# A change to a kernel

A Trainium2 kernel in Tile. Each change is traced through the code before it is run; then its result is given, and at the end why.

## The inputs

From the reference program:

~~~python
D_MODEL = 1024
BATCH = 1
SEQ = 1024
DEPTH = 1
CONV_CH = D_MODEL
CONV_WIDTH = 31
N_HEADS = 16
HEAD_DIM = 64
ATTN_DIM = N_HEADS * HEAD_DIM
DILATION_GROUPS = ((128, 1), (512, 4), (2048, 16))
ATTN_BLOCK = 128
D_FF = 2816
FFN_CONV_WIDTH = 3
EPS = 1e-6
SPLITS = (2 * CONV_CH, 2 * CONV_CH + ATTN_DIM, 2 * CONV_CH + 2 * ATTN_DIM, 2 * CONV_CH + 3 * ATTN_DIM)
IN_COLS = 2 * CONV_CH + 3 * ATTN_DIM + 2 * D_MODEL
kernel_name = "hybrid_conformer_conv_dilated_attn_block"
_drawn_inputs = setup_inputs
def setup_inputs(seed: int = 0) -> dict:
    key = jax.random.key(seed)
    ks = jax.random.split(key, 18)
    f32 = jnp.float32
    def nrm(k, shape, scale):
        return jax.random.normal(k, shape, f32) * scale
    return {
        'x': nrm(ks[0], (BATCH, SEQ, D_MODEL), 1.0),
        'norm1_g': 1.0 + nrm(ks[1], (DEPTH, D_MODEL), 0.1),
        'w_in': nrm(ks[2], (DEPTH, D_MODEL, IN_COLS), D_MODEL ** -0.5),
        'gate_b': nrm(ks[3], (DEPTH, 2 * D_MODEL), 0.02),
        'conv_w': nrm(ks[4], (DEPTH, CONV_WIDTH, CONV_CH), CONV_WIDTH ** -0.5),
        'conv_b': nrm(ks[5], (DEPTH, CONV_CH), 0.02),
        'conv_norm_g': 1.0 + nrm(ks[6], (DEPTH, CONV_CH), 0.1),
        'w_conv_out': nrm(ks[7], (DEPTH, CONV_CH, D_MODEL), CONV_CH ** -0.5),
        'q_norm_g': 1.0 + nrm(ks[8], (DEPTH, HEAD_DIM), 0.1),
        'k_norm_g': 1.0 + nrm(ks[9], (DEPTH, HEAD_DIM), 0.1),
        'w_attn_out': nrm(ks[10], (DEPTH, ATTN_DIM, D_MODEL), ATTN_DIM ** -0.5),
        'w_out': nrm(ks[11], (DEPTH, D_MODEL, D_MODEL), D_MODEL ** -0.5),
        'norm2_g': 1.0 + nrm(ks[12], (DEPTH, D_MODEL), 0.1),
        'w_up': nrm(ks[13], (DEPTH, D_MODEL, 2 * D_FF), D_MODEL ** -0.5),
        'ffn_conv_w': nrm(ks[14], (DEPTH, FFN_CONV_WIDTH, 2 * D_FF), FFN_CONV_WIDTH ** -0.5),
        'ffn_conv_b': nrm(ks[15], (DEPTH, 2 * D_FF), 0.02),
        'w_down': nrm(ks[16], (DEPTH, D_FF, D_MODEL), D_FF ** -0.5),
    }
def setup_inputs(seed=0):
    import zlib
    import numpy as np
    out = dict(_drawn_inputs(seed))
    spreads = {}
    factors = {'gate_b': 8.0, 'conv_b': 4.126, 'q_norm_g': 4.121, 'k_norm_g': 3.58, 'ffn_conv_b': 4.043}
    for name, (base, spread) in spreads.items():
        noise = np.random.default_rng([zlib.crc32(name.encode()), seed]).standard_normal(out[name].shape)
        drawn = base * np.exp(spread * noise) if base else spread * noise
        out[name] = __import__('jax').numpy.asarray(drawn.astype(out[name].dtype))
    for name, factor in factors.items():
        out[name] = (out[name] * factor).astype(out[name].dtype)
    return out
~~~

## The kernel

This version passes the check below. Parts that the changes do not touch are left out, as marked.

~~~python
from collections import deque
from contextlib import ExitStack
import numpy as np
import concourse.bass as bass
import concourse.bacc as bacc
import concourse.tile as tile
from concourse import mybir
from concourse.bass_utils import run_bass_kernel_spmd
from concourse.masks import make_identity
from concourse._compat import with_exitstack
F32 = mybir.dt.float32
F32R = mybir.dt.float32r
# ... lines 13 to 17 left out
P = 128
# ... lines 19 to 54 left out
GATES_AT = (2, 4)
# ... lines 56 to 70 left out
def block_kernel(ctx: ExitStack, tc: tile.TileContext, x, xT, x0, g2, pack, mask,
# ... lines 72 to 75 left out
    wp = ctx.enter_context(tc.tile_pool(name="wp", bufs=1))
# ... lines 77 to 99 left out
        hi = wp.tile([P, 1024], F32R, tag="whi", bufs=4, name=f"hi_{name}")[:, : src.shape[1]]
        lo = wp.tile([P, 1024], F32R, tag="wlo", bufs=4, name=f"lo_{name}")[:, : src.shape[1]]
        split(hi, lo, src)
        return hi, lo
    def wpiece(src, name, raw=None):
        raw = stage(src, name) if raw is None else raw
# ... lines 106 to 192 left out
            hi = wp.tile([P, 1024], F32R, tag="whi", bufs=4, name=f"hi_{name}")
            lo = wp.tile([P, 1024], F32R, tag="wlo", bufs=4, name=f"lo_{name}")
# ... lines 195 to 301 left out
    if True:
# ... lines 303 to 335 left out
        for tt in range(4, 8):
# ... lines 337 to 339 left out
        for tt in range(2):
# ... lines 341 to 372 left out
        def high(half, k, scale=None):
            kw = {} if scale is None else {"scale": scale}
# ... lines 375 to 389 left out
        wfirst = [[wp.tile([P, 1024], F32R, tag=t, bufs=4, name=f"{t}_gv{n}") for n in range(4)] for t in ("whi", "wlo")]
# ... lines 391 to 671 left out
        def sums(n):
            v, g = raws[n][0], raws[n][1]
            s = raws[n][2] = wp.tile([P, 1024], F32, tag="raw", bufs=4, name=f"gs_{n}")
            (v0, v1), (g0, g1), (s0, s1) = ((t[:, 0:512], t[:, 512:]) for t in (v, g, s))
            tt_(s0, g0, g1, add)
            tt_(s1, s0, v0, sub)
            tt_(g0, v0, g0, sub)
            tt_(v1, v1, s1, sub)
# ... lines 680 to 856 left out
        slots = [[wp.tile([P, 1024], F32R, tag=f"w{a}", bufs=4, name=f"qkv_{a}{i}") for a in ("hi", "lo")]
                 for i in range(4)]
        slots.append([p1a.tile([P, 1024], F32R, name=f"qkv_{a}4") for a in ("hi", "lo")])
# ... lines 860 to 898 left out
        def value_raw(chunk, half, to, at=(0, 1)):
# ... lines 900 to 1061 left out
    if True:
# ... lines 1063 to 1236 left out
        slots = [(h, half, n) for h in range(H) for half in range(2) for n in range(4)]
        pts = {}
        late, done = [], None
        for tag, n, dt, bufs in (("pf", 512, F32, 2), ("p7", 512, F32, 2), ("p6", 384, F32, 2), ("p45", 512, F32, 2),
                                 ("p3", 512, F32, 2), ("p2", 384, F32, 2), ("p1", 256, F32, 2), ("p0", 128, F32, 2),
                                 ("st", 8, F32, 4), ("ph", 512, F32R, 3), ("pl", 512, F32R, 3), ("ot", 512, F32, 2)):
            laid[tag] = ready2(tag, [P, n], dt, bufs, f"{tag}_first")
        ENG = mybir.EngineType
        with tc.manual_schedule(engines={ENG.Activation, ENG.DVE, ENG.PE, ENG.Pool}):
            apart = lambda at: at % 8 in APART or not 0 <= at < len(slots)
            pend, at_ = [], []
            tied.update((f"gt{c}", spilled[i]) for c, i in zip(LATE, BEHIND_SPILL))
            for i, number in GATE_PIECES:
                with tc.issue_after(v_highs[i].ins), tc.issue_after(v_lows[i].ins):
                    if not number:
                        fill(1)
                    for _ in range(number):
                        one_piece()
            for at in range(len(slots) + BACK + 1):
                count[2] += 1
                cur = slots[at] if at < len(slots) else None
                front, behind = (FRONT[at % 8], BEHIND[at % 8] + (START[at] if at < BACK else 0)) if cur else TAIL
                new = []
                if cur is not None:
                    h, half, n = cur
                    place = at % 8
                    if place == 4:
                        statistics(h)
                    if at == FIRST_VALUES:
                        with tc.issue_after(queued[0].ins):
                            values(0)
                    elif place == VALUES and h:
                        values(h)
                    if place == 1 and 0 < h < H - 1:
                        tiles[h + 1] = head(h + 1)
                    at_[:] = [at]
                    new = score(h, tiles[h], SCORES[half][n])
                for unit in late:
                    share(*unit)
                if len(pieces) > 2 and apart(at):
                    piece_high(2)
                fill(front)
                for n, soon in enumerate(COPIES):
                    if at == 0 or cur is not None and at > 1 and (at - soon) % 8 == 0 and at - soon < len(slots):
                        by_residue((at - soon) // 8 if at else 0, n)
                if at == BACK + 1:
                    compare(0)
                flips = []
                if BACK <= at < len(slots) + BACK:
                    fh, fhalf, fn = slots[at - BACK]
                    if FLIPS[fhalf][fn]:
                        flips.append(flip(fh, fhalf, FLIPS[fhalf][fn]))
                pend.append(flips)
                while len(pend) > (DEEP if at < len(slots) + NEAR_END else 1):
                    for w in pend.pop(0):
                        done = weigh(*w) or done
                late = []
                if done is not None:
                    result(*done)
                    done = None
                for ago, ready in ((BACK - 3, combine), (BACK - 4, compare)):
                    if BACK <= at - ago < len(slots) and slots[at - ago][1:] == (1, 0):
                        ready(slots[at - ago][0])
                if at == BACK + 1:
                    combine(0)
                for unit in new:
                    powers(*unit)
                if cur is not None and half == 0:
                    late = new
                for ago, n0, send in ((2, 0, far_out), (1, 3, near_to_far), (READ, 0, far_to_near)):
                    if 0 <= at - ago < len(slots) and slots[at - ago][1:] == (1, n0):
                        send(slots[at - ago][0])
                if at == len(slots):
                    p2_cm.__exit__(None, None, None)
                    keep_cm.__exit__(None, None, None)
                    hb2.append(ctx.enter_context(tc.tile_pool(name="hb2a", bufs=1, reuse_waits="tile")))
                    oT = [[hb2[0].tile([P, KT, 512], F32R, tag=f"hb{a}0", name=f"oT{a}0")] for a in range(2)]
                    heads = [o_fetch(0, k) for k in range(0, KT - 2, 2)]
                if at - len(slots) in (4, 5, 8, 9, 10, 11, 12):
                    o_step(heads if at - len(slots) != 9 else [])
                if at == len(slots) + BACK - 4:
                    heads.append(o_fetch(0, KT - 2))
                if at == len(slots) + BACK - 1:
                    ao_raws = [stage(w_ao[c], f"ao{c}") for c in range(2)]
                    for k in (0, 2):
                        o_raws[1, k] = o_raw(1, k)
# ... lines 1323 to 1329 stand in the diff
                if apart(at + 1):
                    piece_high(2)
            for _ in gates:
                piece_low()
                piece_high()
                o_step(heads)
    p2b_cm.__exit__(None, None, None)
    psH_cm.__exit__(None, None, None)
    hb2.append(ctx.enter_context(tc.tile_pool(name="hb2b", bufs=1, reuse_waits="tile")))
    def hb2_tile(shape, dt, tag, name):
        return hb2[int(tag[3])].tile(shape, dt, tag=tag, name=name)
    pR_cm = tc.tile_pool(name="ph3r", bufs=1, side="right", reuse_waits="tile")
    pR = pR_cm.__enter__()
    p3e_cm = tc.tile_pool(name="ph3e", bufs=1, reuse_waits="tile")
    p3e = p3e_cm.__enter__()
    sub, add = ALU.subtract, ALU.add
    tt_ = lambda o, a, b, op: dve.tensor_tensor(out=o, in0=a, in1=b, op=op)
    if True:
        for a in range(2):
            oT[a].append(hb2_tile([P, KT, 512], F32R, f"hb{a}1", f"oT{a}1"))
        with tc.issue_after(settled_o[3].ins):
            ao_first += [wpiece(w_ao[c], f"ao{c}", ao_raws[1] if c == 1 else None) for c in range(1, 4)]
        gated = {}
        r1, r2 = (pR.tile([P, 4, 512], F32, name=f"m_r{i}") for i in range(2))
        fs, fh = p3e.tile([P, 1024], F32, name="form_s"), p3e.tile([P, 1024], F32R, name="form_h")
        def gate_pair(c, half):
            cs = slice(half * 512, half * 512 + 512)
            gg = p3e.tile([P, 2, 512], F32, tag="e", bufs=3, name=f"gg_{c}_{half}")
            gb, ya = gated[c, half] = gg[:, 0], gg[:, 1]
            sp.dma_start(gb, dgate[8 + c][:, cs])
            gated["last"] = sp.dma_start(ya, dya[c][:, cs])
            with tc.issue_after((read_out[H - 1, 1] if c or half else highs[-2]).ins):
                act.activation(gb, gb, AF.Sigmoid, bias=pk[:, C_GB + 8 + c : C_GB + 9 + c])
        for k in range(0, KT, 2):
            if k == KT - 2:
                gate_pair(0, 0)
            later = [o_fetch(1, k)]
            for _ in range(3):
                o_step(later)
        tok = {n: hb1.tile([P, 2, 4, 512], F32R, tag=f"hb{t}", name=f"m_{n}")
               for n, t in (("a11", "00"), ("s3", "01"), ("a12", "10"), ("a22", "11"))}
        def halves(n, k, src):
            split(tok[n][:, 0, k], tok[n][:, 1, k], src)
        def merge(c, w, half):
            if (c, half) not in gated:
                gate_pair(c, half)
            gb, ya = gated.pop((c, half))
            yp = bank_ps(f"yb_{c}_{half}")
            for _ in gemm_half(yp, w, oT, half):
                pass
            k = c % 4
            a, b = r1[:, k], r2[:, k]
            tt_(gb, yp, gb, ALU.mult)
            if c < 4 and not half:
                tt_(b, ya, gb, add)
                halves("a11", k, b)
            elif c < 4:
                tt_(a, ya, gb, add)
                tt_(b, b, a, sub)
                halves("s3", k, b)
            elif half:
                tt_(ya, ya, gb, add)
                halves("a22", k, ya)
                tt_(a, a, ya, add)
                tt_(b, ya, b, sub)
            else:
                tt_(ya, ya, gb, add)
                halves("a12", k, ya)
                halves("s1", k, a)
                halves("s2", k, b)
                tt_(b, ya, b, sub)
        def forms_ahead(f, v, g, s, h):
            l, r = HALVES
            high = lambda o, a: act.activation(o, a, AF.Copy)
            low = lambda o, a, hi: tt_(o, a, hi.bitcast(F32), sub)
            def send(i, *ts):
                for j, t in enumerate(ts):
                    sp.dma_start(dform[f][i + j].bitcast(F32), t.bitcast(F32) if t is h else t)
            if f:
                high(h, v)
# ... lines 1410 to 1429 left out
            send(2, h, g)
            yield
            high(h[:, l], v[:, r])
            yield
            low(h[:, r], v[:, r], h[:, l])
            send(4, h)
        def wo_raw(k, j, i):
            return stage(w_o[j, :, 4 * k + 2 * i : 4 * k + 2 * i + 2, :].rearrange("p a b -> p (a b)"), f"wo{k}{j}_{i}")
        two = lambda t: t.rearrange("p (a b) -> p a b", a=2)
        def wo_split(src, name):
            return [two(t) for t in wsplit(src, name)]
        for half in range(2):
            for c in range(4):
                merge(c, ao_first[c], half)
        ws = [wpiece(w_ao[c], f"ao{c}") for c in range(4, 8)]
        raw = [stage(w_up[f], f"fv{f}") for f in (0, FT, 2)]
        for c in range(4, 8):
            merge(c, ws[c - 4], 1)
            if c == 5:
                for _ in forms_ahead(0, raw[0], raw[1], fs, fh):
                    pass
        for n in ("s1", "s2"):
            tok[n] = hb2_tile([P, 2, 4, 512], F32R, "hb01" if n == "s1" else "hb11", f"m_{n}")
        for _ in forms_ahead(2, raw[2], None, None, fh):
            pass
        b21 = [wo_raw(1, 0, i) for i in range(2)]
        b11 = [wo_raw(0, 0, i) for i in range(2)]
        wof = {n: [] for n in ("b11", "b21")}
        for c in range(4, 8):
            merge(c, ws[c - 4], 0)
            n, src = (("b11", b11), ("b21", b21))[c // 6]
            if c == 5:
                wof[n] = [wo_split(src[i], f"{n}_{i}") for i in range(2)]
        wof["b21"] = [wo_split(b21[i], f"b21_{i}") for i in range(2)]
        tok["s4"] = hb2_tile([P, 2, 4, 512], F32R, "hb10", "m_s4")
        p3e_cm.__exit__(None, None, None)
        p3_cm = tc.tile_pool(name="ph3", bufs=1, reuse_waits="tile")
        p3 = p3_cm.__enter__()
        psW_cm = tc.tile_pool(name="psW", bufs=1, space=PSUM, reuse_waits="tile")
        psW = psW_cm.__enter__()
        ss2 = p3.tile([P, 8, 2], F32, name="ss2")
        junk = p3.tile([P, 512], F32, name="junk")
        rows = {}
        def row(t, pl):
            rows[t] = pl.tile([P, 2, 512], F32, name=f"x2_{t}")
            for j in (0, 1):
                sp.dma_start(rows[t][:, j], x[t * P : (t + 1) * P, j * 512 : j * 512 + 512])
        for t in range(5):
            row(t, p3)
        banks_a = [psW.tile([P, 512], F32, name=f"wa_{t}") for t in range(4)]
        banks_b = {}
        def transpose_raw(src, tt):
            th, c0 = tt // 4, (tt % 4) * P
            wide = big_ps(f"tq_{tt}") if tt < 6 else None
            for kh in range(2):
                ps = bank_ps(f"tq_{tt}_{kh}") if wide is None else wide[:, kh * 512 : kh * 512 + 512]
                for j in range(4):
                    pe.transpose(ps[:, j * P : (j + 1) * P], src[kh][:, j * P : (j + 1) * P], ident)
                if wide is None:
                    act.activation(raws[th][:, kh, :, c0 : c0 + P], ps.rearrange("p (a b) -> p a b", a=4), AF.Copy)
            if wide is not None:
                act.activation(raws[th][:, :, :, c0 : c0 + P], wide.rearrange("p (k a b) -> p k a b", k=2, a=4), AF.Copy)
        def left_high(c, kh):
            q = cols[c]
            act.activation(lefts[kh][:, 0, :, q], raws[0][:, kh, :, q], AF.Copy)
        def left_low(c, kh):
            q = cols[c]
            tt_(lefts[kh][:, 1, :, q], raws[0][:, kh, :, q], lefts[kh][:, 0, :, q].bitcast(F32), sub)
        def block(o, n, t, w, start, stop):
            ts = slice(t % 4 * P, t % 4 * P + P)
            th, tl = tok[n][:, 0], tok[n][:, 1]
            for k in range(4):
                wh, wl = (v[:, k % 2] for v in wof[w][k // 2])
                pe.matmul(o, th[:, k, ts], wh, start=start and k == 0, stop=False, skip_group_check=not start)
                pe.matmul(o, th[:, k, ts], wl, start=False, stop=False, skip_group_check=not start)
                end = pe.matmul(o, tl[:, k, ts], wh, start=False, stop=stop and k == 3, skip_group_check=not start)
            return end
        def add_row(t, j, ps, spare=None):
            tt_(rows[t][:, j], ps, rows[t][:, j], add)
            if spare is not None:
                sp.dma_start(dx2[t][:, j * 512 : j * 512 + 512], rows[t][:, j])
                act.activation(spare, rows[t][:, j], AF.Square, accum_out=ss2[:, t, j : j + 1])
        def wo_rstd(tt):
            s1 = p3.tile([P, 2], F32, tag="s1", bufs=2, name=f"s1_{tt}")
            dve.tensor_tensor(out=s1[:, 0:1], in0=ss2[:, tt, 0:1], in1=ss2[:, tt, 1:2], op=ALU.add)
            rstd_of(s1[:, 1:2], s1[:, 0:1], D, s1[:, 0:1])
            return s1
        def wo_scaled(tt, s1):
            r = rows[tt]
            z = cst.tile([P, 512], F32, tag="f2", bufs=2, name=f"z_{tt}")
            new = int(tt < 4)
            for j, o in ((1 - new, r[:, 1 - new]), (new, z)):
                dve.scalar_tensor_tensor(out=o, in0=r[:, j], scalar=s1[:, 1:2], in1=gb2[:, j * 512 : j * 512 + 512],
                                         op0=ALU.mult, op1=ALU.mult)
            return (r[:, 0], z) if new else (z, r[:, 1])
        def up_weights(f):
            v = stage(w_up[f], f"uv{f}")
            return v, wsplit(v, f"uv{f}")
        def up_half(o, w, i):
            product(o, four(w[0])[:, 4 * i : 4 * i + 4], four(w[1])[:, 4 * i : 4 * i + 4], *left[i], True)
        def up_first(f, w):
            xz = big_ps(f"xz_{f}")
            for i in range(2):
                up_half(xz[:, i * 512 : i * 512 + 512], w, i)
            return xz
        def up_sums(f, v):
            g = stage(w_up[FT + f], f"ug{f}")
            s = wp.tile([P, 1024], F32, tag="raw", bufs=4, name=f"s12_{f}")
            a11, a12, a21, a22 = v[:, 0:512], v[:, 512:], g[:, 0:512], g[:, 512:]
            s1, s2 = s[:, 0:512], s[:, 512:]
            dve.tensor_tensor(out=s1, in0=a21, in1=a22, op=ALU.add)
            dve.tensor_tensor(out=s2, in0=s1, in1=a11, op=ALU.subtract)
            sw = wsplit(s, f"s12_{f}")
            dve.tensor_tensor(out=a21, in0=a11, in1=a21, op=ALU.subtract)
            gw = wsplit(g, f"s3g_{f}")
            dve.tensor_tensor(out=a12, in0=a12, in1=s2, op=ALU.subtract)
            return [four(t) for t in sw], [four(t) for t in gw], a12
        def fetched(f, i, name):
            hi = wp.tile([P, 1024], F32R, tag="whi", bufs=4, name=f"hi_{name}{f}")
            lo = wp.tile([P, 1024], F32R, tag="wlo", bufs=4, name=f"lo_{name}{f}")
            fetch(hi, dform[f][i])
            fetch(lo, dform[f][i + 1])
            return hi, lo
        def fetched4(f):
            hi = wp.tile([P, 1024], F32R, tag="whi", bufs=4, name=f"hi_s4_{f}")[:, 0:512]
            lo = wp.tile([P, 1024], F32R, tag="wlo", bufs=4, name=f"lo_s4_{f}")[:, 0:512]
            fetch(hi, dform[f][4][:, 0:512])
            fetch(lo, dform[f][4][:, 512:])
            return hi, lo
        cols = (slice(0, 256), slice(256, 512))
        sub, add = ALU.subtract, ALU.add
        def high(n, src, q):
            act.activation(blocks[n][:, 0, :, q], src, AF.Copy)
        def low(n, src, q):
            dve.tensor_tensor(out=blocks[n][:, 1, :, q], in0=src, in1=blocks[n][:, 0, :, q].bitcast(F32), op=sub)
        ENG = mybir.EngineType
        with tc.manual_schedule(engines={ENG.Activation, ENG.DVE, ENG.PE}):
            wsum = hb2_tile([P, 4, 1024], F32, "hb00", "wsum")
            b12 = [wo_raw(0, 1, i) for i in range(2)]
            b22 = [wo_raw(1, 1, i) for i in range(2)]
            t1, t2 = [wsum[:, i] for i in range(2)], [wsum[:, 2 + i] for i in range(2)]
            half_w = {}
            def w_part(n, i, src):
                hi, lo = (wp.tile([P, 1024], F32R, tag=f"w{a}", bufs=4, name=f"{a}_{n}_{i}") for a in ("hi", "lo"))
                act.activation(hi, src, AF.Copy)
                tt_(lo, src, hi.bitcast(F32), sub)
                wof.setdefault(n, []).append([two(hi), two(lo)])
            def s4_part(i):
                q = slice(2 * i, 2 * i + 2)
                split(tok["s4"][:, 0, q], tok["s4"][:, 1, q], r2[:, q])
            for m in range(20):
                p, t = divmod(m, 4)
                if p == 0:
                    block(banks_a[t], "a11", t, "b11", True, True)
                elif p == 1:
                    banks_b[t] = bank_ps(f"wb_{t}")
                    block(banks_b[t], "a12", t, "b21", True, True)
                else:
                    block(banks_a[t], ("s2", "s1", "s4")[p - 2], t, ("t2", "t1", "b22")[p - 2], False, True)
                q, u = divmod(m - 1, 4)
                if q == 0:
                    add_row(u, 0, banks_a[u])
                elif q == 1:
                    add_row(u, 0, banks_b[u], banks_b[u])
                elif q == 2:
                    add_row(4 + u, 0, banks_a[u])
                elif q == 3:
                    add_row(4 + u, 1, banks_a[u])
                elif q == 4:
                    add_row(u, 1, banks_a[u], banks_a[u])
                if m == 0:
                    for i in range(2):
                        tt_(t1[i], b12[i], b11[i], sub)
                if m in (1, 2):
                    tt_(t2[m - 1], b22[m - 1], t1[m - 1], sub)
                if m in (4, 5):
                    w_part("t2", m - 4, t2[m - 4])
                    s4_part(m - 4)
                if m == 5:
                    pR_cm.__exit__(None, None, None)
                    p3x_cm = tc.tile_pool(name="ph3x", bufs=1, reuse_waits="tile")
                    p3x = p3x_cm.__enter__()
                    for t in range(5, 8):
                        row(t, p3x)
                    gb2 = p3x.tile([P, D], F32, name="gb2")
                    sp.dma_start(gb2, bass.AP(tensor=g2.tensor, offset=g2.offset, ap=[[0, P], [1, D]]))
                    room = hb1.tile([P, 4, 1024], F32R, tag="hb00", name="form1")
                    for i in range(2):
                        sp.dma_start(room[:, i].bitcast(F32), w_up[1 + i * FT])
                    ahead = forms_ahead(1, *(room[:, i].bitcast(F32) for i in range(3)), room[:, 3])
                if m in (8, 9):
                    w_part("t1", m - 8, t1[m - 8])
                if m in (12, 13):
                    w_part("b22", m - 12, b22[m - 12])
                if m in (11, 14):
                    i = int(m == 14)
                    tt_(t1[i], b22[i], b12[i], sub)
                if m in (16, 17):
                    w_part("t3", m - 16, t1[m - 16])
                if m == 14:
                    b21 = [wo_raw(1, 0, i) for i in range(2)]
                if m in (18, 19):
                    tt_(t2[m - 18], b21[m - 18], t2[m - 18], sub)
                if m in FORM_AT:
                    next(ahead, None)
                if m == 18:
                    rstds = [wo_rstd(0)]
                if m == 19:
                    rstds.append(wo_rstd(1))
                    scaled = [wo_scaled(0, rstds[0])]
            for _ in ahead:
                pass
            add_row(3, 1, banks_a[3], banks_a[3])
            psW_cm.__exit__(None, None, None)
            psA[0] = ctx.enter_context(tc.tile_pool(name="psA2", bufs=2, space=PSUM, reuse_waits="tile"))
            raws = [hb2_tile([P, 2, 4, 512], F32, tag=f"hb{1 - a}0", name=f"h2raw{a}") for a in range(2)]
            lefts = [hb2_tile([P, 2, 4, 512], F32R, tag=f"hb{a}1", name=f"h2left{a}") for a in range(2)]
            left = [(lefts[i][:, 0], lefts[i][:, 1]) for i in range(2)]
            def seven(t):
                banks_b[t] = bank_ps(f"wc_{t}")
                block(banks_b[t], "s3", t, "t3", True, True)
            def fourth(t):
                block(banks_b[t], "a22", t, "t4", False, True)
            seven(4)
            raw0 = stage(w_up[0], "uv0")
            w0 = hb1.tile([P, 4, 1024], F32R, tag="hb10", name="uv0")
            w0 = w0[:, 0], w0[:, 1]
            for i in range(2):
# ... lines 1658 to 1674 stand in the diff
            add_row(6, 1, banks_b[6], junk)
            seven(7)
            add_row(4, 0, banks_b[4], banks_b[4])
            tt_(w0[1], raw0, w0[0].bitcast(F32), sub)
            transpose_raw(scaled[3], 3)
            rstds.append(wo_rstd(4))
            left_low(0, 0)
            fourth(5)
            left_high(1, 0)
            add_row(7, 1, banks_b[7], junk)
            left_high(1, 1)
            scaled.append(wo_scaled(4, rstds[4]))
            left_low(0, 1)
            left_low(1, 0)
            fourth(6)
            add_row(5, 0, banks_b[5], banks_b[5])
            left_low(1, 1)
            rstds.append(wo_rstd(5))
            fourth(7)
            transpose_raw(scaled[4], 4)
            add_row(6, 0, banks_b[6], banks_b[6])
            scaled.append(wo_scaled(5, rstds[5]))
            s6 = wo_rstd(6)
            add_row(7, 0, banks_b[7], banks_b[7])
            x6 = wo_scaled(6, s6)
            s7 = wo_rstd(7)
            xz0 = big_ps("xz_0")
            up_half(xz0[:, 0:512], w0, 0)
            transpose_raw(scaled[5], 5)
            up_half(xz0[:, 512:1024], w0, 1)
            w1 = fetched(1, 5, "uv")
            w2 = fetched(2, 5, "uv")
            forms0 = [[four(t) for t in fetched(0, i, n)] for i, n in ((0, "s12_"), (2, "s3g_"))]
            b11, b21 = raws[0][:, 0], raws[0][:, 1]
            b12, b22 = raws[1][:, 0], raws[1][:, 1]
            view = lambda t: t.rearrange("p (a b) -> p a b", a=4)
            tt_ = lambda o, a, b, op: dve.tensor_tensor(out=o, in0=a, in1=b, op=op)
            t1 = [view(wp.tile([P, 1024], F32, tag="raw", bufs=4, name=f"cb_t1_{i}")) for i in range(2)]
            xc = wp.tile([P, 1024], F32, tag="raw", bufs=4, name="xc")
            hb1_cm.__exit__(None, None, None)
            p4r_cm = tc.tile_pool(name="ph4r", bufs=1, side="right", reuse_waits="tile")
            p4r = p4r_cm.__enter__()
            t3 = [view(p4r.tile([P, 1024], F32, tag="st", bufs=2, name=f"cb_t3_{i}")) for i in range(2)]
            blocks = {n: p4r.tile([P, 2, 4, 512], F32R, name=f"blk_{n}") for n in ("t1", "t3", "t2")}
            q = cols[0]
            tt_(t1[0], b12[:, :, q], b11[:, :, q], sub)
            high("t1", t1[0], q)
            tt_(t3[0], b22[:, :, q], b12[:, :, q], sub)
            high("t3", t3[0], q)
            x7 = wo_scaled(7, s7)
            low("t1", t1[0], q)
            low("t3", t3[0], q)
            tt_(t3[0], t3[0], b11[:, :, q], add)
            transpose_raw(x6, 6)
            xz1 = big_ps("xz_1")
            up_half(xz1[:, 0:512], w1, 0)
            transpose_raw(x7, 7)
            up_half(xz1[:, 512:1024], w1, 1)
            high("t2", t3[0], q)
            act.activation(xc[:, 0:512], xz0[:, 0:512], AF.Copy)
            p3x_cm.__exit__(None, None, None)
            p3_cm.__exit__(None, None, None)
            p4_cm = tc.tile_pool(name="ph4", bufs=1, reuse_waits="tile")
            p4 = p4_cm.__enter__()
            for n in ("b22", "t4"):
                blocks[n] = p4.tile([P, 2, 4, 512], F32R, name=f"blk_{n}")
            blk = {n: (t[:, 0], t[:, 1]) for n, t in blocks.items()}
            xz2 = [bank_ps(f"xz_2{i}") for i in range(2)]
            for i in range(2):
                up_half(xz2[i], w2, i)
            q = cols[1]
            tt_(t3[1], b22[:, :, q], b12[:, :, q], sub)
            high("t3", t3[1], q)
            low("t2", t3[0], cols[0])
            low("t3", t3[1], q)
            tt_(t3[1], t3[1], b11[:, :, q], add)
            high("t2", t3[1], q)
            tt_(t1[1], b12[:, :, q], b11[:, :, q], sub)
            high("t1", t1[1], q)
            low("t2", t3[1], q)
# ... lines 1755 to 1785 left out
    if True:
# ... lines 1787 to 1824 left out
        def wload(k, j, fs, pl):
            raw = pl.tile([P, G * 512], F32, tag="raw" if pl is wp else "wr", bufs=4,
# ... lines 1827 to 1856 left out
    with tc.tile_pool(name="ph5", bufs=1, reuse_waits="tile") as p5_:
# ... lines 1858 to 1861 left out
        def gload(k, half, fs, dst=None):
            raw = dst if dst is not None else p5_.tile([P, G * 512], F32, tag="gr", bufs=4, name=f"gr{k}{half}_{fs[0]}")
# ... lines 1864 to 1872 left out
        def mac(banks, g, w, nf, start, stop, only=None, cols=slice(0, 512)):
            (gh, gl), (wh, wl) = g, w
            for n in range(4) if only is None else only:
# ... lines 1876 to 1882 left out
        tt = lambda o, a, b, op: dve.tensor_tensor(out=o, in0=a, in1=b, op=op)
# ... lines 1884 to 1891 left out
        for fs in groups:
            if fs not in groups[:2]:
                w = wload(0, 0, fs, wp)
            elif fs is groups[1]:
                rs11 = [residual(0, n, 0) for n in range(4)]
            with tc.issue_after((last_u if fs is groups[-2] else copied).ins) if fs in groups[2:] else ExitStack():
                g = early.pop(0) if early else gsplit(gload(0, 0, fs), f"b11_{fs[0]}")
                first2.append((g, rooms0 if fs is groups[0] else rooms if fs is groups[1] else wsplit(w, f"a11_{fs[0]}")))
            if fs is groups[1]:
# ... lines 1901 to 1908 left out
            elif fs is not groups[0]:
                mac(X, *first2[-1], len(fs), False, fs is groups[-1])
# ... lines 1911 to 1924 left out
        for fs in groups:
            s2, t2 = part("s2", fs), part("t2", fs)
            first, last = fs is groups[0], fs is groups[-1]
# ... lines 1928 to 1931 left out
            s1, t1 = wsplit(a21, f"s1_{fs[0]}"), gsplit(b12, f"t1_{fs[0]}")
            mac(Y, t1, s1, len(fs), first, last)
# ... lines 1934 to 1938 left out
        for fs in groups:
            s2, t2 = part("s2", fs), part("t2", fs)
            first, last = fs is groups[0], fs is groups[-1]
# ... lines 1942 to 1958 left out
        for fs in groups:
            s2, t2 = part("s2", fs), part("t2", fs)
            first, last = fs is groups[0], fs is groups[-1]
# ... lines 1962 to 1990 left out
        for banks, cols, queue in ((X, left, act), ([None] * 3 + [Y[0]], right, sp)):
            for i, (p2, p4, nf, last) in enumerate(ends):
                mac(banks, *p4, nf, i == 0 and cols is right, last, [3], cols)
# ... lines 1994 to 1996 left out
def _mask():
    def logs(dist, left=None):
        cnt = ((dist <= 128).astype(np.int64) + ((dist % 4 == 0) & (dist <= 512)) + (dist % 16 == 0)) * (dist >= 0)
        if left is not None:
# ... lines 2001 to 2051 left out
~~~

## The check

Each version is built for the chip and then run in the instruction-level simulator with its race detector on. The run must end, and the outputs must be finite and agree with the reference within bounds. A version can fail by a data race, a semaphore race, a deadlock, NaN or inf, wrong values, a read of memory that it has not written, or a refusal by the build. The simulator fills memory that was never written with NaN and refuses most reads of bytes that still belong to an earlier tile. Tile gives a tile its slot at its first write; tiles of one tag take their slots in the order in which the code first writes them, while other ready work may be reordered; a deadlock over slots is found when the kernel is built.

## Change 1, to the kernel above

~~~diff
--- before.py
+++ after.py
@@ -1323,7 +1323,7 @@
                     ao_first = [wpiece(w_ao[0], "ao0", ao_raws[0])]
                 if apart(at):
                     piece_low()
-                if at % 8 in GATES_AT or cur is None:
+                if at % 8 in GATES_AT and cur is not None:
                     gates_times()
                 with tc.issue_after(last_v.ins) if not at else ExitStack():
                     fill(behind)
@@ -1658,17 +1658,17 @@
                 w_part("t4", i, t2[i])
             act.activation(w0[0], raw0, AF.Copy)
             rstds.append(wo_rstd(2))
-            scaled.append(wo_scaled(1, rstds[1]))
             seven(5)
             transpose_raw(scaled[0], 0)
             add_row(4, 1, banks_b[4], junk)
             rstds.append(wo_rstd(3))
+            scaled.append(wo_scaled(1, rstds[1]))
+            seven(6)
+            add_row(5, 1, banks_b[5], junk)
             scaled.append(wo_scaled(2, rstds[2]))
-            seven(6)
+            fourth(4)
             transpose_raw(scaled[1], 1)
-            add_row(5, 1, banks_b[5], junk)
             scaled.append(wo_scaled(3, rstds[3]))
-            fourth(4)
             left_high(0, 0)
             left_high(0, 1)
             transpose_raw(scaled[2], 2)
~~~

### Trace

1. The diff, in order.
 - Hunk 1 (the attention loop): the guard of `gates_times()` goes from `at % 8 in GATES_AT or cur is None` to `at % 8 in GATES_AT and cur is not None`. It touches when `gates_times()` runs.
 - Hunk 2a: `scaled.append(wo_scaled(1, rstds[1]))` moves from before `seven(5)` to after `rstds.append(wo_rstd(3))`. It touches tag `s1` (bufs=2, pool `p3`), tag `f2` (bufs=2, pool `cst`) and `rows[1]`.
 - Hunk 2b: `add_row(5, 1, banks_b[5], junk)` now comes ahead of `wo_scaled(2, ...)`, and `fourth(4)` comes ahead of `transpose_raw(scaled[1], 1)`. These touch `banks_b[4]`, `banks_b[5]`, `junk` and the `big_ps` banks.

2. Hunk 1, counts. `slots` has 16 * 2 * 4 = 128 entries. Trips with `at % 8` of 2 or 4 below 128 give 32 calls before and after. For `at` from 128 to 128 + BACK, `cur` is None, so each of those BACK + 1 trips loses its call. Does the lost work ever run? `for _ in gates:` after the loop, with `piece_low()`, `piece_high()` and `o_step(heads)`, reads like a drain of what remains. The bodies of `gates_times`, `gates` and the piece helpers are left out, so whether the tail's `piece_high(2)` can fill the four `whi` slots too early is not decidable from the printed lines. This hunk stays open.

3. Hunk 2, tag `f2`. `z_0` is made by `wo_scaled(0)` at `m == 19`, and `z_1` by the moved `wo_scaled(1)`. `z_2` needs the slot of `z_0`, whose reader is `transpose_raw(scaled[0], 0)`; that transpose precedes `wo_scaled(2)` in the new order. `z_3` needs the slot of `z_1`; `transpose_raw(scaled[1], 1)` still precedes `wo_scaled(3)`. The `f2` rotation closes.

4. Hunk 2, PSUM. `fourth(4)` accumulates into `banks_b[4]` with `start=False`. The partial sum there is read by `add_row(4, 1, banks_b[4], junk)`, which still precedes it in code. The PSUM page of the Trainium skill says that hardware allows a synchronised read of a partial sum in the middle of a group; here `seven(4)` calls `block` with `stop` True, so its group is closed at that read, and Tile supplies the wait. `add_row(4, 0, ...)` still comes after `fourth(4)`. `add_row(5, 1)` follows `seven(5)`. No operand changes engine or memory, so this part closes.

5. Hunk 2, tag `s1`. `wo_rstd` makes `s1 = p3.tile([P, 2], F32, tag="s1", bufs=2, ...)` and writes it first with `dve.tensor_tensor(out=s1[:, 0:1], ...)`. `wo_scaled` reads `scalar=s1[:, 1:2]` on the same engine. Is each old tile read out before its slot is wanted again?
 - `m == 18`: `s1_0` takes slot 0.
 - `m == 19`: `s1_1` takes slot 1; `wo_scaled(0, rstds[0])` then reads `s1_0`, after which slot 0 can be released.
 - `rstds.append(wo_rstd(2))`: `s1_2` takes slot 0.
 - `rstds.append(wo_rstd(3))`: `s1_3` needs a slot. Slot 1 holds `s1_1`, whose reader `wo_scaled(1, rstds[1])` is now the next line. Slot 0 holds `s1_2`, whose reader `wo_scaled(2, rstds[2])` is later still.

6. Could the old order have met the same state? There, `wo_scaled(1, rstds[1])` stood directly after `wo_rstd(2)`, so slot 1 was read out before `s1_3`. The move inverts exactly that pair.

7. Could the scheduler lift `wo_scaled(1)` ahead of the write of `s1_3`? These lines sit at the indentation of the body of `with tc.manual_schedule(engines={ENG.Activation, ENG.DVE, ENG.PE}):`, and DVE is in the set, so DVE keeps code order. The VectorE queue is strict FIFO as well, by the TensorE page of the Trainium skill. The DVE write of `s1_3` waits for a release that a later DVE instruction must give. That is a cycle within one queue, with no dependence on timing.

8. Weighing. The `s1` cycle is certain on every schedule and found when slots are assigned at the build. The open question in hunk 1 could at worst add another stall over weight slots or drop work, and neither outranks it. The forecast is a deadlock: `s1_3` asks for a third slot of a two-slot tag while `s1_1` and `s1_2` are both still unread.

Verdict before the run: it deadlocks (chance of passing: 3 in 100).

### Result

The version deadlocked.

~~~text
DeadlockException: Deadlock detected!
Tile hi_uv1_10483 (needed by I-10485, InstDMACopy from kernel.py::146) is waiting for a slot of tag 'whi' of pool 'wp' (bufs=4); all of that tag's slots are held by hi_t3_0_10132, hi_t3_1_10153, hi_t4_0_10227, hi_t4_1_10231.
Tile lo_uv1_10484 (needed by I-10486, InstDMACopy from kernel.py::146) is waiting for a slot of tag 'wlo' of pool 'wp' (bufs=4); all of that tag's slots are held by lo_t3_0_10133, lo_t3_1_10154, lo_t4_0_10228, lo_t4_1_10232.
Tile s1_3_10266 (needed by I-10267, InstTensorTensor from kernel.py::1514) is waiting for a slot of tag 's1' of pool 'ph3' (bufs=2); all of that tag's slots are held by s1_1_10193, s1_2_10236.
If the tiles on a line above must be live at the same time, raise bufs= for their tag or give some of them another tag.
  line 2048, in kernel: with tile.TileContext(nc, schedule_with_timeline_sim=True) as tc:
~~~

## Trying a fix

Steps 5 to 7 found it: `s1_3` waits for tag `s1` (bufs=2), held by `s1_1` and `s1_2`; the stalled `whi`/`wlo` lines follow. A repair can read `s1_1` before `wo_rstd(3)`; swapping those two lines does so and keeps the other moves.

~~~diff
--- before.py
+++ after.py
@@ -1662,6 +1662,6 @@
             transpose_raw(scaled[0], 0)
             add_row(4, 1, banks_b[4], junk)
+            scaled.append(wo_scaled(1, rstds[1]))
             rstds.append(wo_rstd(3))
-            scaled.append(wo_scaled(1, rstds[1]))
             seven(6)
             add_row(5, 1, banks_b[5], junk)
~~~

`wo_scaled(1)` frees the slot of `s1_1` before `s1_3` is written, and every later `s1` write likewise follows the read of the tile two before it. `seven(7)` and `fourth(7)` can then run and free the `t3` and `t4` weights. The remaining risk is hunk 1, whose helpers are left out; the message names no stalled tile from the attention loop, so a hidden fault there is unlikely. Chance of passing: 90 in 100.

The patched version passed the check.

The run confirms that this swap suffices, and that both hunks otherwise pass the check together; it tests neither hunk alone, and the patched version was not run on a chip. The patch cures the fault. It gives up one part of the change: `wo_rstd(3)` no longer stands ahead of `wo_scaled(1, rstds[1])`, which still stands behind `add_row(4, 1, banks_b[4], junk)`. The printed lines show no second place to mend.

## Why change 1 failed

A first write on an engine kept in code order cannot take a slot whose release rests on a later instruction of that same engine. The rule comes from slots being given at the first write and from DVE being listed in `tc.manual_schedule`. Before the change, each write of tag `s1` from the third on followed the `wo_scaled` call that reads the tile two before it, so two slots were enough.

On a chip. The build stops while the instructions are being ordered, so no program exists and nothing reaches a chip.

The trace in hindsight. The forecast was right, and by the right cause. Steps 5 and 6 decided it, and step 7 supplied the fixed DVE order.

Step 2 rested on left-out bodies and left hunk 1 open. The patched version keeps that guard and passes, so the suspicion about a stall or lost work there is not what failed. The `whi` tiles held are output-projection weights, not gate weights. Step 3's `f2` rotation and step 4's PSUM order are the same in the patched version, which agrees with both.

To carry over. When a move leaves a reader of a rotating tile behind a later first write of the same tag, and both stand on one engine kept in code order, count the earlier tiles that are still unread at that write: if they fill all `bufs` slots and each waits for a later instruction of that engine, the build deadlocks.
